# A change to a kernel

A Trainium2 kernel in raw Bass. Each change is traced through the code before it is run; then its result is given, and at the end why.

## The inputs

From the reference program:

~~~python
D_MODEL = 1024
BATCH = 1
SEQ = 1024
DEPTH = 2
DEC_BATCH = 8
DEC_SEQ = 8
PAST_LEN = 8192
PAGE_SIZE = 128
N_HEADS = 4
DQK = D_MODEL // (2 * N_HEADS)
DV = D_MODEL // N_HEADS
QK_WIDTH = N_HEADS * DQK
V_WIDTH = N_HEADS * DV
GATE_RANK = 16
GATE_TAU = 16.0
D_FF = -(-8 * D_MODEL // (3 * 256)) * 256
CHUNK = 64
EPS = 1e-6
FORGET_BIAS = 3.0
N_MLSTM = (DEPTH + 1) // 2
N_GLA = DEPTH // 2
MLSTM_IN = 2 * QK_WIDTH + 2 * V_WIDTH + 2 * N_HEADS
GLA_IN = 2 * QK_WIDTH + 2 * V_WIDTH + GATE_RANK
SPLIT_MAIN = [QK_WIDTH, 2 * QK_WIDTH, 2 * QK_WIDTH + V_WIDTH, 2 * QK_WIDTH + 2 * V_WIDTH]
kernel_name = "hybrid_mlstm_gla_decoder_step"
_drawn_inputs = setup_inputs
def setup_inputs(seed: int = 0) -> dict:
    key = jax.random.key(seed)
    ks = jax.random.split(key, 24)
    f32 = jnp.float32
    nrm = lambda k, shape, s: jax.random.normal(k, shape, f32) * s
    gain = lambda k, shape: 1.0 + nrm(k, shape, 0.05)
    return {
        "x_prompt": nrm(ks[0], (BATCH, SEQ, D_MODEL), 1.0),
        "x_sample": nrm(ks[1], (DEC_BATCH, DEC_SEQ, D_MODEL), 1.0),
        "state_mlstm_C": nrm(ks[2], (N_MLSTM, DEC_BATCH, N_HEADS, DQK, DV), 0.1),
        "state_mlstm_n": nrm(ks[3], (N_MLSTM, DEC_BATCH, N_HEADS, DQK), 0.5),
        "state_mlstm_m": nrm(ks[4], (N_MLSTM, DEC_BATCH, N_HEADS), 1.0),
        "state_gla_S": nrm(ks[5], (N_GLA, DEC_BATCH, N_HEADS, DQK, DV), 0.1),
        "g_pre_mix": gain(ks[6], (DEPTH, D_MODEL)),
        "g_post_mix": gain(ks[7], (DEPTH, D_MODEL)),
        "g_pre_ffn": gain(ks[8], (DEPTH, D_MODEL)),
        "g_post_ffn": gain(ks[9], (DEPTH, D_MODEL)),
        "w_in_mlstm": nrm(ks[10], (N_MLSTM, D_MODEL, MLSTM_IN), D_MODEL ** -0.5),
        "b_i_mlstm": nrm(ks[11], (N_MLSTM, N_HEADS), 0.1),
        "b_f_mlstm": FORGET_BIAS + nrm(ks[12], (N_MLSTM, N_HEADS), 0.5),
        "g_head_mlstm": gain(ks[13], (N_MLSTM, V_WIDTH)),
        "w_out_mlstm": nrm(ks[14], (N_MLSTM, V_WIDTH, D_MODEL), V_WIDTH ** -0.5),
        "w_in_gla": nrm(ks[15], (N_GLA, D_MODEL, GLA_IN), D_MODEL ** -0.5),
        "w_gate2_gla": nrm(ks[16], (N_GLA, GATE_RANK, QK_WIDTH), GATE_RANK ** -0.5),
        "b_gate_gla": nrm(ks[17], (N_GLA, QK_WIDTH), 0.1),
        "g_head_gla": gain(ks[18], (N_GLA, V_WIDTH)),
        "w_out_gla": nrm(ks[19], (N_GLA, V_WIDTH, D_MODEL), V_WIDTH ** -0.5),
        "w_ffn_gate": nrm(ks[20], (DEPTH, D_MODEL, D_FF), D_MODEL ** -0.5),
        "w_ffn_up": nrm(ks[21], (DEPTH, D_MODEL, D_FF), D_MODEL ** -0.5),
        "w_ffn_down": nrm(ks[22], (DEPTH, D_FF, D_MODEL), D_FF ** -0.5),
    }
def setup_inputs(seed=0):
    import zlib
    import numpy as np
    out = dict(_drawn_inputs(seed))
    spreads = {}
    factors = {}
    for name, (base, spread) in spreads.items():
        noise = np.random.default_rng([zlib.crc32(name.encode()), seed]).standard_normal(out[name].shape)
        drawn = base * np.exp(spread * noise) if base else spread * noise
        out[name] = __import__('jax').numpy.asarray(drawn.astype(out[name].dtype))
    for name, factor in factors.items():
        out[name] = (out[name] * factor).astype(out[name].dtype)
    return out
~~~

## The kernel

This version passes the check below. Parts that the changes do not touch are left out, as marked.

~~~python
from contextlib import ExitStack
import numpy as np
import concourse.bass as bass
from concourse import mybir
F32 = mybir.dt.float32
F32R = mybir.dt.float32r
U32 = mybir.dt.uint32
ALU = mybir.AluOpType
ACT = mybir.ActivationFunctionType
P = 128
D = 1024
KD = D // P
# ... lines 13 to 16 left out
L = 128
NC = SEQ // L
H = 4
DV = 256
# ... lines 21 to 45 left out
    def __init__(self, kind, layer, blk, i, j=0):
        self.kind, self.layer, self.blk, self.i, self.j = kind, layer, blk, i, j
# ... lines 48 to 67 left out
class Plan:
    def __init__(self):
        self.units = []
        self.at = {}
# ... lines 72 to 95 left out
        self.at[u.kind, u.layer, u.blk, u.i, u.j] = len(self.units)
# ... lines 97 to 109 left out
    def ffn(self, layer, blk):
        U = lambda kind, i, j=0: Unit(kind, layer, blk, i, j)
        out = [U("G", 0), U("U", 0), U("G", 1), U("U", 1)]
        for b in range(PAIRS - 1):
            if layer == 1 and blk == 1 and b < PAIRS - 2:
                gate = Seven("G")
                up = Seven("U", gate)
# ... lines 117 to 130 left out
        at, n = 0, 0
# ... lines 132 to 198 left out
    def tag(self, unit, *tag):
        self.units[unit].tags.append(tag)
def schedule(plan):
    at, units = plan.at, plan.units
# ... lines 203 to 330 left out
def mlstm(plan, blk, slots):
    tag = plan.tag
    chunks = [c for c in CHUNKS[blk] if c < NC]
    tag(slots[0][0] - (2 - blk), "mload", chunks[0])
    for c, (a, b, d, e) in zip(chunks, slots):
# ... lines 336 to 341 stand in the diff
    if blk:
        tag(e, "ma", NC)
# ... lines 344 to 346 left out
def gla(plan, blk, first, slots):
    tag = plan.tag
    tag(first, "lload", CHUNKS[blk][0])
    for c, u in zip(CHUNKS[blk], slots):
# ... lines 351 to 356 left out
        tag(u + 1, "l1" if c < NC else "l2", c)
        if c < NC:
            tag(u + 2, "l2", c)
            tag(u + 3, "lb", c)
            tag(u + 4, "le", c)
            if c + 1 in CHUNKS[blk]:
                tag(u + 5, "lvt", c + 1)
    if blk:
        return samples(plan, 1, u + 2, "le")
    return u + 5
def samples(plan, layer, u, last):
    tag = plan.tag
    tag(u - layer, "sp", layer, 0)
    at, ends = ((0, 1, 1, 2, 3, 3, 4, 4), (2, 5)) if layer else ((1, 2, 5, 6, 7, 8, 11, 12), (6, 12))
    for j in range(NB):
        tag(u + at[j], "ss", layer, j)
        if j % 4 == 3:
            tag(u + ends[j // 4], "sh", layer, j // 4)
# ... lines 375 to 412 left out
def wait(eng, sem, value):
    if value > 0:
        eng.wait_ge(sem, value)
# ... lines 416 to 419 left out
def memory(nc, ctx):
    g = Program()
    g.ps = ctx.enter_context(nc.psum_tensor("ps", [P, 8, 512], F32))
# ... lines 423 to 425 left out
    base = nc.sbuf_base - REGION
# ... lines 427 to 429 left out
    t_base = nc.sbuf_base
    g.HH[0] = sb("HH0", [P, KD, NT[0]], F32R)
    g.HL[0] = sb("HL0", [P, KD, NT[0]], F32R)
    t_end = nc.sbuf_base
    sb("t_end", [P, 4 * GW[1]])
    g.TH3 = nc.alloc_sbuf_tensor_at("t3_hi", [P, 4, GW[1]], F32R, offset=t_end)
    t_size = 4 * 4 * GW[1] * 4
    g.TH = nc.alloc_sbuf_tensor_at("t_hi", [P, 4, 4, GW[1]], F32R, offset=t_base)
    g.TL = nc.alloc_sbuf_tensor_at("t_lo", [P, 4, 4, GW[1]], F32R, offset=t_base + t_size)
    g.S2H = sb("s2_hi", [P, 512], F32R)
    g.S2L = sb("s2_lo", [P, 512], F32R)
    g.S1H = sb("s1_hi", [P, 512], F32R)
# ... lines 442 to 447 stand in the diff
    g.wlo = sb("w_lo", [P, NW, 1024], F32R)
# ... lines 449 to 455 stand in the diff
    g.avg = sb("avg", [P, P])
    g.avgr = sb("avg_r", [P, P], F32R)
# ... lines 458 to 476 left out
    at = {"n": 0, "m": 0, "l": 0}
    def piece(tag, name, shape, offset=None, dt=F32):
        size = -(-int(np.prod(shape[1:])) * 4 // 32) * 32
        if offset is None:
            offset = at[tag]
            at[tag] += size
        assert offset + size <= REGION, (tag, name, offset + size)
        return nc.alloc_sbuf_tensor_at(f"{tag}_{name}", shape, dt, offset=base + offset)
    n = g.n = Program()
    n.xs = piece("n", "xs", [P, KD, NT[1]])
    g.XR = nc.alloc_sbuf_tensor_at("xs_r", [P, KD, NT[1]], F32R, offset=base)
    g.TP = [nc.alloc_sbuf_tensor_at(f"t{i}_hi", [P, 4, GW[1]], F32R, offset=base + at["n"] + i * 16 * GW[1]) for i in range(3)]
    n.R = piece("n", "rstd", [P, NT[1]])
    n.acc = piece("n", "sum", [P, NT[1]])
    parts = at["n"]
    n.sq = piece("n", "sq", [P, 2, NT[1]])
    n.parts = piece("n", "sum_parts", [P, 2, NT[1]], parts, F32R)
    n.t = piece("n", "normed", [P, 2, NT[1]])
    g.SF = piece("n", "s2_s4", [P, 512])
    g.S4H = piece("n", "s4_hi", [P, 512], dt=F32R)
# ... lines 497 to 504 stand in the diff
    m.TT = piece("m", "y_gated", [P, KD, L])
    m.QB = piece("m", "q_batch", [P, 4, P])
    m.KB = piece("m", "k_batch", [TS, 4, P])
    m.CS = piece("m", "sample_state", [P, CRING, 2, DV + 1], at["m"])
    at["m"] += 4 * 2 * (DV + 1) * 4
    m.QK = piece("m", "qk", [P, 2 * H, L])
    vt = at["m"]
    m.VT = piece("m", "vt", [P, 8, L])
    m.AS = piece("m", "sample_scores", [TS, H, P], vt + 64)
    x = g.x = Program()
    x.QK = piece("l", "qkb", [P, 3 * H, L])
# ... lines 516 to 523 stand in the diff
    x.YN = piece("l", "y_normed", [P, H, DV])
    x.KD = piece("l", "k_decayed", [P, H, L], yn)
    levels = at["l"]
    x.XL = piece("l", "levels", [P, NLV, H, L])
    x.CS = piece("l", "sample_state", [P, CRING, 2, DV], levels)
    x.QB = piece("l", "q_batch", [P, 4, P], levels + 12288)
    x.KB = piece("l", "k_batch", [TS, 4, P], 0)
    x.AS = piece("l", "sample_scores", [TS, H, P], 2048)
# ... lines 532 to 536 left out
SEMS = (
# ... lines 538 to 543 left out
    "qk_landed", "vt_landed", "u_landed", "wi_landed", "o_landed", "zeroed", "values_landed", "column_turned", "column_copied", "s_ready", "k_turned", "v_turned",
    "masked", "decays", "q_ready", "k_ready", "scores", "k_copied", "v_copied", "num", "kv", "small", "sq_ready",
    "ln_ready", "est", "yn", "state_added", "y_turned", "y_gated", "y_hi", "y_lo",
# ... lines 547 to 553 stand in the diff
    units, norms = plan.units, plan.norms
    s = {name: nc.alloc_semaphore(name) for name in SEMS}
    for name, n in RINGS:
        s[name] = [nc.alloc_semaphore(f"{name}{j}") for j in range(n)]
    every = [x for v in s.values() for x in (v if isinstance(v, list) else [v])]
    ps = g.ps
    M0 = 4
# ... lines 561 to 586 left out
    def TURNS(layer, c):
        return 5 * layer + c - 3
# ... lines 589 to 593 left out
    def gate_part(u, n, low):
# ... lines 595 to 612 left out
    before = None
# ... lines 614 to 632 left out
    def unit(kind, layer, blk, i, j=0):
# ... lines 634 to 690 left out
    with nc.Block() as block:
        @block.sync
        def _(sp):
            def load(n):
                u = units[n]
                wait(sp, s["w_lo"], n - NW + 1)
                if n - NW in sevens:
                    sp.wait_ge(s["sums"], 4 * (sevens[n - NW].g + 1))
                cols = 512 if u.narrow else 1024
                sp.dma_start(g.wst[:, n % NW, 0:cols], weight(u)[:, 0:cols]).then_inc(s["w_landed"][n % NW], 16)
            def xload(n):
# ... lines 702 to 705 left out
                if n == 8:
                    sp.wait_ge(s["t_lo"], 8)
# ... lines 708 to 780 left out
            def m_qkv(c):
# ... lines 782 to 789 left out
                wait(sp, s["v_turned"], TURNS(0, c) - 1)
                sp.dma_start(g.m.VT[:, :, 0:n], g.PT[8:16, :, span(c)].rearrange("m p t -> p m t")
                             ).then_inc(s["vt_landed"], 16)
            def values(layer, c):
                V = (g.x if layer else g.m).V
                wait(sp, s["kv"], NC * layer + c)
                sp.dma_start(V[:, :, 0:DV], g.VD[layer, c].rearrange("t (h v) -> t h v", h=H)
                             ).then_inc(s["values_landed"], 16)
            def m_rows(c):
                n = SIZE(c)
                wait(sp, s["num"], c)
                sp.dma_start(g.m.A[:, :, 0:n], g.UW[0, :, span(c)].partition_broadcast(P)).then_inc(s["u_landed"], 16)
                sp.dma_start(g.m.QW[:, :, 0:n], g.UW[1, :, span(c)].partition_broadcast(P)).then_inc(s["wi_landed"], 16)
# ... lines 803 to 849 left out
            def lload(c):
                blk = BLOCK(c)
                region_free(1, blk)
                if blk:
                    sp.wait_ge(s["prod"], 5 * len(GROUPS))
# ... lines 855 to 858 left out
            def l_o(c):
                if c in (0, 4):
                    landed(1, BLOCK(c), 24)
                if c >= 4:
                    sp.wait_ge(s["v_turned"], TURNS(1, c))
                o_load(c, 1)
            def lb(c):
# ... lines 866 to 875 left out
            def state_out(layer):
                sp.wait_ge(s["state_added"], NC * (layer + 1))
                dst = a["S_prompt" if layer else "C_prompt"].rearrange("l b h d v -> (l b d) h v")
                sp.dma_start(dst, g.C[:, :, 0:DV]).then_inc(s["outs"], 16)
# ... lines 880 to 895 left out
            def le(c):
                if c == NC:
                    state_out(1)
            def l2(c):
                if c == NC:
                    l_o(c)
            def ss(layer, j):
                if j == 0 and layer:
                    sp.wait_ge(s["level_done"], 8 * NC + 4)
                elif j == 0:
                    sp.wait_ge(s["s_ready"], NC + 1)
                    sp.wait_ge(s["k_turned"], NC + 1)
                    sp.wait_ge(s["v_turned"], TURNS(0, NC))
# ... lines 909 to 918 left out
            def sh(layer, half):
# ... lines 920 to 958 left out
        def _(pe):
# ... lines 960 to 1091 left out
            def seven_first(z):
# ... lines 1093 to 1097 left out
                half_product(g.whi[:, a, 0:512], g.wlo[:, a, 0:512], quarter(HH, 0, 0), quarter(HL, 0, 0), X).then_inc(s["prod"], 1)
                pe.wait_ge(s["s_lo"], 3 * z.g + 1)
                if z.first_of:
                    pe.wait_ge(s["t_lo"], z.first_of)
                vacant(z.vacated[1])
                half_product(g.S2H, g.S2L, t_high(z, 2), t_low(z, 2), Y).then_inc(s["prod"], 1)
                pe.wait_ge(s["s_lo"], 3 * z.g + 2)
                vacant(z.vacated[2])
                half_product(g.S1H, g.S1L, t_high(z, 0), t_low(z, 0), Z).then_inc(s["prod"], 1)
                pe.wait_ge(s["w_lo"], z.n + 2)
                pe.wait_ge(s["left_dve"], z.u2)
                half_product(g.whi[:, b, 0:512], g.wlo[:, b, 0:512], t_high(z, 1), t_low(z, 1), Y, False
                             ).then_inc(s["prod"], 1)
            def seven_second(z):
# ... lines 1112 to 1120 left out
                pe.wait_ge(s["s_lo"], 3 * z.g + 3)
                pe.wait_ge(s["left_dve"], z.c22)
                half_product(g.S4H, g.S4L, quarter(HH, 1, 1), quarter(HL, 1, 1), Z, False).then_inc(s["prod"], 1)
# ... lines 1124 to 1182 left out
            def column():
                pe.wait_ge(s["rstd_steps"], 5)
                for c in range(4):
                    mm = pe.matmul(ps[:, M0 + 3, c:c + 1], g.Y[0][0:1, 6, c * L:(c + 1) * L], g.ones[0:1, 0:1],
                                   start=True, stop=True)
                mm.then_inc(s["column_turned"], 1)
            def mgates(blk, j):
# ... lines 1190 to 1203 left out
                pe.matmul(ps[:, M0 + 3, c0 * H:c1 * H], g.ones[0:H, :], g.DD[:, c0:c1, :].rearrange("p c h -> p (c h)"),
# ... lines 1205 to 1222 left out
            def v_turns(c, layer, VT):
                n = SIZE(c)
                pe.wait_ge(s["vt_landed"], 16 * TURNS(layer, c))
                wait(pe, s["y_gated"], 9 * layer + c)
# ... lines 1227 to 1250 stand in the diff
                if c < NC:
                    pe.wait_ge(s["yn"], NC * layer + c + 1)
                    pe.wait_ge(s["state_added"], NC * layer + c + 1)
# ... lines 1254 to 1310 left out
            def l1(c):
                level(c, 0)
                level(c, 1)
                pe.wait_ge(s["k_copied"], NC + 1 + c + 1)
                level(c, 2)
                level(c, 3)
            def l2(c):
                if c < 4:
                    wait(pe, s["y_gated"], 9 + c)
                else:
                    pe.wait_ge(s["v_copied"], TURNS(1, c))
                pe.wait_ge(s["k_copied"], NC + 1 + c + 1)
                for v in range(4, NLV):
                    level(c, v)
                if c < NC:
                    pe.wait_ge(s["merged"], 8 * c + 2)
# ... lines 1327 to 1345 stand in the diff
            def ss(layer, j):
                x = g.x if layer else g.m
# ... lines 1348 to 1350 left out
                if j == 0:
                    pe.wait_ge(s["spread"], layer + 1)
                    pe.wait_ge(s["q_ready"], (9 * layer + NC) + 1)
                    pe.wait_ge(s["v_copied"], TURNS(layer, NC))
                    pe.wait_ge(s["k_copied"], (9 * layer + NC) + 1)
                if j == NB // 2:
                    pe.wait_ge(s["half_yn"], 2 * layer + 1)
                if j == NB - 1 and not layer:
                    for i in range(H):
                        mm = pe.matmul(ps[:, M0, 288 + i * NB:288 + (i + 1) * NB], x.KW[0:TS, i, :], g.bmr[:, 0:NB],
                                       start=True, stop=True)
                    mm.then_inc(s["keys_summed"], 1)
                if j % 2 == 0:
                    for f in range(4):
                        t = slice(32 * f, 32 * f + 32)
                        pe.matmul(out[t, :], x.AS[0:TS, h, t], x.V[0:TS, h, :], start=True, stop=False,
# ... lines 1367 to 1381 left out
                for st in (2 * j, 2 * j + 1):
                    for e in range(2):
                        t = slice(32 * e, 32 * e + 32)
                        mm = pe.matmul(ps[:, M0 + 2 + e, DV * (st % 2):DV * (st % 2 + 1)], x.KB[t, st % 4, :],
                                       x.V[t, h, 0:DV], start=True, stop=True, tile_position=BY_ROWS[e])
# ... lines 1387 to 1399 left out
        def _(act):
# ... lines 1401 to 1405 left out
            def hi(n):
# ... lines 1407 to 1410 left out
                if u.second:
                    act.wait_ge(s["sums"], 4 * u.seven.g + 1)
                if u.narrow:
                    act.activation(gate_part(u, n, 0), gate_columns(u, n), ACT.Copy).then_inc(s["w_hi"], 1)
                    return
                act.activation(g.whi[:, n % NW, :], g.wst[:, n % NW, :], ACT.Copy).then_inc(s["w_hi"], 1)
# ... lines 1417 to 1422 left out
            def s2_s1_high(z):
                act.wait_ge(s["sums"], 4 * z.g + 2)
                wait(act, s["prod"], 5 * (z.g - 1) + 2)
                act.activation(g.S2H[:, :], g.SF[:, :], ACT.Copy).then_inc(s["s_hi"], 1)
                act.wait_ge(s["sums"], 4 * z.g + 3)
                wait(act, s["prod"], 5 * (z.g - 1) + 3)
                act.activation(g.S1H[:, :], g.S1[:, :], ACT.Copy).then_inc(s["s_hi"], 1)
            def s4_high(z):
                act.wait_ge(s["sums"], 4 * z.g + 4)
                wait(act, s["prod"], 5 * z.g)
                act.activation(g.S4H[:, :], g.SF[:, :], ACT.Copy).then_inc(s["s_hi"], 1)
            def first_copy(z):
                act.wait_ge(s["prod"], 5 * z.g + 1)
# ... lines 1436 to 1442 left out
                elif z.gated0:
                    act.wait_ge(s["gated"], z.gated0 - 1)
                act.activation(U3(z), ps[:, z.banks[0], 0:GW[1]], ACT.Copy).then_inc(s["left_act"], 1)
# ... lines 1446 to 1451 left out
            def proj_silu(z, j):
# ... lines 1453 to 1455 left out
                act.activation(E, E, ACT.Silu).then_inc(s["p_silu"], 1)
# ... lines 1457 to 1462 left out
            def second_silu(z):
                act.wait_ge(s["left_dve"], z.c21)
                act.activation(g.E[:, 1, :], g.E[:, 1, :], ACT.Silu).then_inc(s["silu"], 1)
                table["now"] = "silu"
            def third_silu(z):
                act.wait_ge(s["left_dve"], z.c12)
                act.activation(g.E[:, 0, GW[1]:], g.E[:, 0, GW[1]:], ACT.Silu).then_inc(s["silu"], 1)
                table["now"] = "silu"
            def hid_high(z):
                for j, c in enumerate((1, 0)):
                    act.wait_ge(s["left_dve"], z.c11)
                    act.wait_ge(s["gated"], z.gated0 + 2 + j)
                    act.activation(g.hh[:, c, :], g.E[:, c, :], ACT.Copy).then_inc(s["hid_hi_ready"], 1)
# ... lines 1476 to 1508 left out
            def t_half(norm, i):
                act.wait_ge(s["t_sum"], 4 * (norm - 5))
# ... lines 1511 to 1513 left out
                act.activation(out, quarter(g.n.xs, *T_PLACE[i]), ACT.Copy).then_inc(s["t_hi"], 1)
            def evict(n, u):
                b = u.blk
                if u.kind == "P":
# ... lines 1518 to 1525 left out
                    if u.part is not None:
                        for grp, (slot, stored) in zip(u.groups, u.places):
# ... lines 1528 to 1530 left out
                            act.activation(g.E[:, slot, 0:NT[0]], ps[:, grp.bank, :], ACT.Copy).then_inc(s["left_act"], 1)
# ... lines 1532 to 1547 left out
                elif u.kind == "W":
# ... lines 1549 to 1560 left out
                    act.activation(grouped(g.Y[b][:, u.i, :], b), bank(grp.bank, b), ACT.Copy).then_inc(s["left_act"], 1)
# ... lines 1562 to 1574 left out
                elif u.kind == "U":
                    act.wait_ge(s["left_dve"], u.groups[0].ev)
                    act.activation(g.hh[:, u.i % 2, 0:NT[b]], g.E[:, 2, 0:NT[b]], ACT.Copy).then_inc(s["hid_hi_ready"], 1)
# ... lines 1578 to 1601 left out
            def last():
# ... lines 1603 to 1613 left out
                for k, b0 in LAST_BANK.items():
                    act.wait_ge(s["x_met"], k + 1)
                    act.activation(grouped(g.n.xs[:, k, 0:NT[1]], 1), bank(b0, 1), ACT.Copy).then_inc(s["x_summed"], 1)
            def split(n, which):
                N = norms[n]
                i = N.sum1 if which else N.sum0
                if N.part[which] == 0:
                    act.wait_ge(s["consts_first"], 32)
                    act.activation(g.avgr[:, :], g.avg[:, :], ACT.Copy).then_inc(s["avg_ready"], 1)
                act.wait_ge(s["summed"], SUM(i, 8))
                act.activation(sum_part(N.blk, 0), g.n.acc[:, 0:NT[N.blk]], ACT.Copy).then_inc(s["sum_hi"], 1)
# ... lines 1625 to 1631 left out
            def pre(n, k0, k1):
                N = norms[n]
                b = N.blk
                for k in range(k0, k1):
                    act.wait_ge(s["normed"], SUM(N.pre0 - 1, k + 1))
                    act.activation(g.HH[b][:, k, :], normed(N, k), ACT.Copy).then_inc(s["norm_hi"], 1)
# ... lines 1638 to 1669 left out
            def ma(c):
# ... lines 1671 to 1675 left out
                for h in range(H):
                    ins = act.activation(m.A[0:n, h, 0:n], m.A[0:n, h, 0:n], ACT.Exp, bias=nat(c, 0, h))
                ins.then_inc(s["decays"], 1)
                act.wait_ge(s["k_turned"], c + 1)
                wait(act, s["kv"], c)
# ... lines 1681 to 1688 stand in the diff
                    return
                act.wait_ge(s["v_turned"], TURNS(layer, c))
                wait(act, s["kv"], NC * layer + c)
                act.activation(V[0:n, :, 0:DV], ps[0:n, M0:M0 + 2, :].rearrange("p b (h v) -> p (b h) v", h=2), ACT.Copy
                               ).then_inc(s["v_copied"], 1)
# ... lines 1694 to 1709 left out
            def y_high(c, layer):
# ... lines 1711 to 1715 left out
                act.activation(g.HH[b][:, :, AT(c):AT(c) + n], TT[:, :, 0:n], ACT.Copy).then_inc(s["y_hi"], 1)
# ... lines 1717 to 1739 left out
            def la1(c):
# ... lines 1741 to 1744 left out
                wait(act, s["num"], NC + c)
# ... lines 1746 to 1752 left out
                act.activation(x.QW[:, :, 0:n], B, ACT.Exp, scale=ITAU).then_inc(s["eb"], 1)
# ... lines 1754 to 1760 left out
            def la(c):
                x, n = g.x, SIZE(c)
                v_copy(c, 1, x.V)
                act.wait_ge(s["k_turned"], NC + 1 + c + 1)
# ... lines 1765 to 1770 stand in the diff
                for h in range(H):
                    ins = act.activation(x.YN[:, h, :], ps[:, M0 + h // 2, (h % 2) * DV:(h % 2 + 1) * DV], ACT.Square,
                                         accum_out=g.SM[:, 3, h:h + 1])
                ins.then_inc(s["sq_ready"], 1)
                rms(L, 0, H, s["sq_ready"], s["ln_ready"], s["est"], NC + c + 1)
            def le(c):
                y_high(c, 1)
            def sh(layer, half):
# ... lines 1779 to 1791 left out
                ins.then_inc(s["half_sq"], 1)
                rms(P, 2 * half, 2 * half + 2, s["half_sq"], s["half_ln"], s["half_est"], i + 1)
# ... lines 1794 to 1800 stand in the diff
                act.wait_ge(s["x_landed"][k], 16)
                act.activation(g.HH[0][:, k, :], g.n.xs[:, k, 0:NT[0]], ACT.Copy,
# ... lines 1803 to 1830 left out
        def _(dve):
            def lo(n):
                dve.wait_ge(s["w_hi"], n + 1)
                u = units[n]
                if u.narrow:
                    dve.tensor_tensor(gate_part(u, n, 1), gate_columns(u, n), gate_part(u, n, 0).bitcast(F32),
                                      ALU.subtract).then_inc(s["w_lo"], 1)
                    return
                dve.tensor_tensor(g.wlo[:, n % NW, :], g.wst[:, n % NW, :], g.whi[:, n % NW, :].bitcast(F32),
                                  ALU.subtract).then_inc(s["w_lo"], 1)
# ... lines 1841 to 1851 left out
            def summed(z, j):
                dve.wait_ge(s["sums"], 4 * z.g + j)
            def s3_s2(z):
# ... lines 1855 to 1857 left out
                dve.tensor_tensor(stage(n + 1, 0), stage(n, 0), stage(n + 1, 0), ALU.subtract).then_inc(s["sums"], 1)
                summed(z, 1)
                wait(dve, s["s_lo"], 3 * z.g)
                dve.tensor_tensor(g.SF[:, :], stage(n + 1, 1), stage(n + 1, 0), ALU.subtract).then_inc(s["sums"], 1)
            def s1_sum(z):
                summed(z, 2)
                wait(dve, s["prod"], 5 * (z.g - 1) + 3)
                dve.tensor_tensor(g.S1[:, :], g.SF[:, :], stage(z.n, 0), ALU.add).then_inc(s["sums"], 1)
            def s4_sum(z):
                summed(z, 3)
                dve.wait_ge(s["s_lo"], 3 * z.g + 1)
                dve.tensor_tensor(g.SF[:, :], stage(z.n, 1), g.SF[:, :], ALU.subtract).then_inc(s["sums"], 1)
            def s_low(z, j):
                dve.wait_ge(s["s_hi"], 3 * z.g + j + 1)
                hi, lo, full = ((g.S2H, g.S2L, g.SF), (g.S1H, g.S1L, g.S1), (g.S4H, g.S4L, g.SF))[j]
                dve.tensor_tensor(lo[:, :], full[:, :], hi[:, :].bitcast(F32), ALU.subtract).then_inc(s["s_lo"], 1)
            def add_to(out, bank, u):
                return dve.tensor_tensor(out, ps[:, bank, 0:GW[1]], u, ALU.add).then_inc(s["left_dve"], 1)
            def u2_sum(z):
                dve.wait_ge(s["prod"], 5 * z.g + 2)
# ... lines 1878 to 1882 left out
                else:
                    wait(dve, s["gated"], z.gated0)
# ... lines 1885 to 1889 left out
            def u3_c22(z):
                dve.wait_ge(s["prod"], 5 * z.g + 4)
# ... lines 1892 to 1895 left out
                wait(dve, s["gated"], z.gated0)
                add_to(g.UC[:, :] if z.kind == "U" else second_tile(z)[:, GW[1]:], z.banks[2], U3(z))
            def gain(z, j):
                v = z.a if j else z.b
                dve.wait_ge(s["p_silu"], z.opened0 + 1 + j)
# ... lines 1901 to 1913 left out
            def c12(z):
                dve.wait_ge(s["prod"], 5 * z.g + 5)
# ... lines 1916 to 1920 left out
            def gate(z):
                for E, up, silu, left in ((g.E[:, 1, GW[1]:], g.UC[:, :], 1, z.c22), (g.E[:, 1, 0:GW[1]], U3(z), 1, z.c21),
                                          (g.E[:, 0, GW[1]:], U2(z), 2, z.c12)):
                    dve.wait_ge(s["silu"], z.mate.silu0 + silu)
                    dve.wait_ge(s["left_dve"], left)
                    dve.tensor_tensor(E, up, E, ALU.mult).then_inc(s["gated"], 1)
# ... lines 1927 to 2000 left out
            def t_sum(norm, i):
# ... lines 2002 to 2004 left out
                wait(dve, s["t_sum"], 4 * (norm - 6) + i)
                x = g.n.xs
                dve.tensor_tensor(quarter(x, *out), quarter(x, *a), quarter(x, *b), ALU.subtract).then_inc(s["t_sum"], 1)
            def t_half(norm, i):
                dve.wait_ge(s["t_hi"], 4 * (norm - 6) + i + 1)
                x = quarter(g.n.xs, *T_PLACE[i])
                if norm == 7:
                    dve.tensor_tensor(g.TL[:, i], x, g.TH[:, i].bitcast(F32), ALU.subtract).then_inc(s["t_lo"], 1)
                    return
                high = g.TP[i] if i < 3 else g.TH3
                dve.tensor_tensor(quarter(g.XR, *T_PLACE[i]), x, high[:, :, :].bitcast(F32), ALU.subtract
                                  ).then_inc(s["t_lo"], 1)
            def evict(n, u):
# ... lines 2018 to 2050 left out
                elif u.kind == "U":
# ... lines 2052 to 2055 left out
                    if gate.seven:
                        dve.wait_ge(s["left_act"], gate.seven.c11)
                        dve.wait_ge(s["silu"], gate.seven.silu0 + 2 - u.i % 2)
# ... lines 2059 to 2064 left out
                    dve.tensor_tensor(g.hl[:, u.i % 2, 0:NT[b]], pr, g.hh[:, u.i % 2, 0:NT[b]].bitcast(F32),
                                      ALU.subtract).then_inc(s["hid_lo_ready"], 1)
# ... lines 2067 to 2090 left out
            def split(n, which):
                N = norms[n]
                dve.wait_ge(s["sum_hi"], N.part[which] + 1)
                dve.tensor_tensor(sum_part(N.blk, 1), g.n.acc[:, 0:NT[N.blk]], sum_part(N.blk, 0).bitcast(F32),
                                  ALU.subtract).then_inc(s["sum_lo"], 1)
# ... lines 2096 to 2148 left out
            def pre(n, k0, k1):
# ... lines 2150 to 2154 left out
                def low(k):
                    dve.wait_ge(s["norm_hi"], SUM(N.pre0, k + 1))
                    dve.tensor_tensor(g.HL[b][:, k, :], normed(N, k), g.HH[b][:, k, :].bitcast(F32),
                                      ALU.subtract).then_inc(s["norm_lo"], 1)
# ... lines 2159 to 2169 left out
            def mgates(blk, j):
# ... lines 2171 to 2215 left out
                elif j == 2:
# ... lines 2217 to 2220 left out
                    step(dve.tensor_tensor(U, T1, M, ALU.subtract))
                    step(dve.tensor_tensor(I, I, T1, ALU.subtract))
# ... lines 2223 to 2244 left out
                    if blk:
                        ins = dve.tensor_copy(g.NAT[0:TS, NC:NC + 1, 0:H], nat[0:TS, NC:NC + 1, 0:H])
                    ins.then_inc(s["nat_copied"], 1)
# ... lines 2248 to 2253 stand in the diff
                mask = g.mask if c < NC else g.mask8
                dve.wait_ge(s["u_landed"], 16 * (c + 1))
                dve.tensor_tensor(A, A, mask[:, :].unsqueeze(1).to_broadcast([n, H, n]), ALU.add).then_inc(s["masked"], 1)
                dve.wait_ge(s["wi_landed"], 16 * (c + 1))
                dve.wait_ge(s["qk_landed"], 16 * (c + 1))
                dve.tensor_tensor(m.QW[:, :, 0:n], m.QK[:, 0:H, 0:n], m.QW[:, :, 0:n], ALU.mult).then_inc(s["q_ready"], 1)
# ... lines 2260 to 2265 stand in the diff
                dve.wait_ge(sem, base + 1)
                dve.scalar_tensor_tensor(SM(1), SM(0), -1.0, SM(0), ALU.mult, ALU.max).then_inc(sem, 1)
                dve.wait_ge(sem, base + 2)
# ... lines 2269 to 2271 left out
            def mb(c):
                m = g.m
                dve.wait_ge(s["num"], c + 1)
# ... lines 2275 to 2291 left out
            def md(c):
                dve.wait_ge(s["kv"], c + 1)
                for h in range(H):
                    if c == 0:
                        ins = dve.tensor_copy(g.C[:, h, :], ps[:, M0 + h, 0:DV + 1])
                        continue
                    ins = dve.scalar_tensor_tensor(g.C[:, h, :], g.C[:, h, :], g.DEC[:, c, h:h + 1],
                                                   ps[:, M0 + h, 0:DV + 1], ALU.mult, ALU.add)
                ins.then_inc(s["state_added"], 1)
            def y_gate(c, layer):
# ... lines 2302 to 2314 left out
                dve.tensor_tensor(g.HL[b][:, :, AT(c):AT(c) + n], TT, g.HH[b][:, :, AT(c):AT(c) + n].bitcast(F32),
                                  ALU.subtract).then_inc(s["y_lo"], 1)
            def me(c):
                y_gate(c, 0)
            def lgate(blk, h):
# ... lines 2320 to 2327 left out
                dve.tensor_tensor(Y[:, 2, :], Y[:, 2, :], Y[:, 1, :], ALU.subtract).then_inc(s["b_summed"], 1)
# ... lines 2329 to 2338 left out
            def level_args(c, v0, v1):
                x, n = g.x, SIZE(c)
                B = x.QK[:, 2 * H:3 * H, 0:n]
                for v in range(v0, v1):
# ... lines 2343 to 2348 left out
                    dve.tensor_tensor(halves(X, w, 1), halves(B, w, 1), mid, ALU.subtract).then_inc(s["args"], 1)
# ... lines 2350 to 2360 left out
            def la1(c):
# ... lines 2362 to 2364 left out
                if c in (0, 4, NC):
                    wait(dve, s["num"], NC + c)
                    dve.memset(x.A[:, :, :], 0.0).then_inc(s["cleared"], 1)
# ... lines 2368 to 2378 left out
            def la2(c):
# ... lines 2380 to 2385 left out
                dve.tensor_tensor(x.QW[:, :, 0:n], x.QW[:, :, 0:n], q, ALU.mult).then_inc(s["q_ready"], 1)
# ... lines 2387 to 2390 left out
            def merge(c, v0, v1):
                x, n = g.x, SIZE(c)
                A = x.A[0:n, :, 0:n]
                for v in range(v0, v1):
# ... lines 2395 to 2399 left out
                    wait(dve, s["num"], NC + c)
                    wait(dve, s["merged"], i + v)
                    b, at = LEVEL_BANK[v]
                    if v < NLV:
# ... lines 2404 to 2406 left out
                        dve.copy_predicated(halves(A, w, 1), mask.unsqueeze(1).to_broadcast(shape),
                                            ps[0:n, M0 + b, at:at + H * m].rearrange("p (h b t) -> p h b t", h=H, t=w)
                                            ).then_inc(s["merged"], 1)
                    else:
                        mask = g.lmask[0:n, NLV * L // 2:NLV * L // 2 + n]
                        dve.copy_predicated(A, mask.unsqueeze(1).to_broadcast([n, H, n]),
                                            ps[0:n, M0 + b, 0:H * n].rearrange("p (h t) -> p h t", h=H)
                                            ).then_inc(s["merged"], 1)
# ... lines 2415 to 2423 stand in the diff
                for h in range(H):
                    if c == 0:
                        ins = dve.tensor_copy(g.C[:, h, 0:DV], ps[:, M0 + 2 + h // 2, (h % 2) * DV:(h % 2 + 1) * DV])
                        continue
                    ins = dve.scalar_tensor_tensor(g.C[:, h, 0:DV], g.C[:, h, 0:DV], g.EBL[:, c % 2, h:h + 1],
# ... lines 2429 to 2445 left out
            def le(c):
# ... lines 2447 to 2449 left out
            def prepare(layer, j):
                x = g.x if layer else g.m
                if j == 0:
                    wait(dve, s["q_ready"], 9 * layer + NC + 1)
                    wait(dve, s["k_copied"], 9 * layer + NC + 1)
                    wait(dve, s["v_turned"], TURNS(layer, NC))
                    wait(dve, s["merged"] if layer else s["scores"], 8 * NC + 4 if layer else NC + 1)
# ... lines 2457 to 2459 left out
                    dve.tensor_copy(x.AS[:, :, :].rearrange("p h (f u) -> p h f u", f=4)[:, :, :, 0:16],
                                    x.A[0:TS, :, 0:TS].rearrange("p h (f u) -> p h f u", f=4)).then_inc(s["spread"], 1)
                for st in (2 * j, 2 * j + 1):
# ... lines 2463 to 2470 left out
                    dve.tensor_copy(x.QB[:, st % 4, :].rearrange("p (e u) -> p e u", e=2)[:, :, at:at + DS],
                                    batches(x.QW[:, h, 0:TS], r)).then_inc(s["qb"], 1)
# ... lines 2473 to 2476 left out
            def ss(layer, j):
                x = g.x if layer else g.m
                if j + 1 < NB:
                    prepare(layer, j + 1)
# ... lines 2481 to 2491 left out
            def sh(layer, half):
# ... lines 2493 to 2497 left out
                else:
# ... lines 2499 to 2503 left out
                    if half:
                        dve.wait_ge(s["state_added"], NC)
                        dve.tensor_copy(g.NS[:, NB * H:].unsqueeze(2), g.C[:, :, DV:DV + 1]).then_inc(s["n_saved"], 1)
# ... lines 2507 to 2514 left out
                                            None, ALU.mult)
                ins.then_inc(s["half_yn"], 1)
# ... lines 2517 to 2523 stand in the diff
            for k in range(KD):
                dve.wait_ge(s["x_landed"][k], 16)
                dve.wait_ge(s["norm_hi"], k + 1)
                j = norms[0].pre + k
                dve.scalar_tensor_tensor(g.HL[0][:, k, :], g.n.xs[:, k, 0:NT[0]], g.vec[:, j:j + 1],
                                         g.HH[0][:, k, :].bitcast(F32), ALU.mult, ALU.subtract).then_inc(s["norm_lo"], 1)
# ... lines 2530 to 2581 left out
    after = np.where(s <= l, 0.0, NEG).astype(f)
# ... lines 2583 to 2605 left out
        for at, part in copies(gates):
# ... lines 2607 to 2655 left out
~~~

## The check

Each version is built for the chip and then run in the instruction-level simulator with its race detector on. The run must end, and the outputs must be finite and agree with the reference within bounds. A version can fail by a data race, a semaphore race, a deadlock, NaN or inf, wrong values, a read of memory that it has not written, or a refusal by the build. The simulator fills memory that was never written with NaN and refuses most reads of bytes that still belong to an earlier tile. The race detector takes semaphore waits and drains, with what follows from them, as order. Queue order serves between TensorE's matmuls and transposes, except in the row-tile case below; on another engine it does not order a compute instruction's write after an earlier compute instruction's read, whatever the distance. It also counts as data races, when nothing orders them, two engines on one PSUM bank and 32-partition quadrant, reads included; two matmuls from different row tiles of one tiling mode into one bank and quadrant; and two Pool instructions in which different Q7 cores both read or both write the same 16 partitions, the cores being counted from each operand's start partition. A wait on an engine's compute instruction covers its earlier compute instructions. Most reads of SBUF or PSUM bytes last written under another tensor's name are refused, padding included.

## Change 1, to the kernel above

~~~diff
--- before.py
+++ after.py
@@ -336,6 +336,7 @@
         tag(a, "ma", c)
         if blk:
             tag(a + blk, "mv", c)
+        tag(a + 1, "mp", c)
         tag(b, "mb", c)
         tag(d, "md", c)
         tag(e, "me", c)
@@ -442,6 +443,9 @@
     s1 = nc.sbuf_base
     g.S1 = sb("s1", [P, 512])
     g.S1L = nc.alloc_sbuf_tensor_at("s1_lo", [P, 512], F32R, offset=s1)
+    g.VH = nc.alloc_sbuf_tensor_at("v_hi", [P, H, DV + 2], F32R, offset=s1 - 3 * 2048)
+    g.KH = nc.alloc_sbuf_tensor_at("k_hi", [P, H, P], F32R, offset=t_end)
+    g.AH = nc.alloc_sbuf_tensor_at("scores_hi", [P, H, L], F32R, offset=t_end + 2048)
     g.Y = [sb(f"Y{b}", [P, KD, NT[b]]) for b in range(2)]
     g.wst = sb("w_stage", [P, NW, 1024])
     g.whi = sb("w_hi", [P, NW, 1024], F32R)
@@ -449,7 +453,9 @@
     g.hh = sb("hid_hi", [P, 2, NT[1]], F32R)
     g.hl = sb("hid_lo", [P, 2, NT[1]], F32R)
     g.E = sb("evicted", [P, 3, NT[1]])
+    up = nc.sbuf_base
     g.UP = sb("proj_sums", [P, 2, GW[1]])
+    g.AL = nc.alloc_sbuf_tensor_at("scores_lo", [P, H, L], F32R, offset=up)
     g.C = sb("state", [P, H, DV + 1])
     g.ident = sb("ident", [P, P])
     g.ones = sb("ones", [P, P])
@@ -497,8 +503,12 @@
     g.S4L = piece("n", "s4_lo", [P, 512], dt=F32R)
     g.UC = piece("n", "up_corner", [P, GW[1]])
     m = g.m = Program()
+    v = at["m"]
     m.V = piece("m", "v_one", [P, H, DV + 1])
+    m.VL = piece("m", "v_lo", [P, H, DV + 1], v, F32R)
+    k = at["m"]
     m.KW = piece("m", "k_weighted", [P, H, P])
+    m.KL = piece("m", "k_lo", [P, H, P], k, F32R)
     m.QW = piece("m", "q_weighted", [P, H, L])
     m.A = piece("m", "scores", [P, H, L])
     m.YN = piece("m", "y_normed", [P, H, DV])
@@ -516,8 +526,12 @@
     vt = at["l"]
     x.VT = piece("l", "vt", [P, 8, L])
     x.TT = piece("l", "y_gated", [P, KD, L], vt)
+    v = at["l"]
     x.V = piece("l", "v", [P, H, DV])
+    x.VL = piece("l", "v_lo", [P, H, DV], v, F32R)
+    k = at["l"]
     x.KW = piece("l", "k", [P, H, P])
+    x.KL = piece("l", "k_lo", [P, H, P], k, F32R)
     x.QW = piece("l", "q_decayed", [P, H, L])
     x.A = piece("l", "scores", [P, H, L])
     yn = at["l"]
@@ -547,7 +561,7 @@
     "args", "level_exp", "level_ready", "level_done", "merged", "eb", "kd_arg", "kd_exp", "kd_ready", "cleared",
     "n_ready", "spread", "qb_zeroed", "qb", "kb", "b_inter", "b_state", "b_added", "n_saved", "keys_summed", "half_yn", "half_sq", "half_ln", "half_est",
     "half_small", "outs", "y_stored",
-    "sums", "s_hi", "s_lo", "t_sum", "t_hi", "t_lo", "prod", "silu", "gated", "p_silu",
+    "sums", "s_hi", "s_lo", "t_sum", "t_hi", "t_lo", "prod", "silu", "gated", "p_silu", "kva_hi", "kva_lo",
 )
 RINGS = (("w_landed", NW), ("x_landed", KD), ("stored", 3), ("c_landed", CRING), ("c_stored", CRING))
 def program(nc, g, plan, a):
@@ -1227,24 +1241,24 @@
                 for j in range(8):
                     mm = pe.transpose(ps[0:n, M0 + j // 4, (j % 4) * P:(j % 4 + 1) * P], VT[:, j, 0:n], g.ident[:, :])
                 mm.then_inc(s["v_turned"], 1)
+            def three(out, high, low, vh, vl, stop=True):
+                pe.matmul(out, low, vh, start=True, stop=False)
+                pe.matmul(out[:, 0:DV], high, vl, start=False, stop=False)
+                return pe.matmul(out, high, vh, start=False, stop=stop)
             def mb(c):
                 pe.wait_ge(s["zeroed"], 1 + BLOCK(c))
-                pe.wait_ge(s["k_copied"], c + 1)
-                if c < 4:
-                    pe.wait_ge(s["values_landed"], 16 * (c + 1))
-                else:
-                    pe.wait_ge(s["v_copied"], TURNS(0, c))
                 pe.wait_ge(s["q_ready"], c + 1)
-                pe.wait_ge(s["scores"], c + 1)
+                pe.wait_ge(s["kva_lo"], 3 * c + 3)
                 for h in range(H):
+                    mm = three(ps[:, M0 + h, 0:DV + 2], g.AH[:, h, :], g.AL[:, h, :], g.VH[:, h, :], g.m.VL[:, h, 0:DV],
+                               c == 0)
                     if c:
-                        pe.matmul(ps[:, M0 + h, 0:DV + 1], g.m.QW[:, h, :], g.C[:, h, :], start=True, stop=False)
-                    mm = pe.matmul(ps[:, M0 + h, 0:DV + 1], g.m.A[:, h, :], g.m.V[:, h, :], start=c == 0, stop=True)
+                        mm = pe.matmul(ps[:, M0 + h, 0:DV + 1], g.m.QW[:, h, :], g.C[:, h, :], start=False, stop=True)
                 mm.then_inc(s["num"], 1)
             def md(c):
                 pe.wait_ge(s["yn"], c + 1)
                 for h in range(H):
-                    mm = pe.matmul(ps[:, M0 + h, 0:DV + 1], g.m.KW[:, h, :], g.m.V[:, h, :], start=True, stop=True)
+                    mm = three(ps[:, M0 + h, 0:DV + 2], g.KH[:, h, :], g.m.KL[:, h, :], g.VH[:, h, :], g.m.VL[:, h, 0:DV])
                 mm.then_inc(s["kv"], 1)
             def y_turns(c, layer):
                 YN = (g.x if layer else g.m).YN
@@ -1327,19 +1341,17 @@
                 level(c, NLV)
             def lb(c):
                 x = g.x
-                if c < 4:
-                    pe.wait_ge(s["values_landed"], 16 * (4 + c + 1))
-                pe.wait_ge(s["merged"], 8 * c + 8)
                 pe.wait_ge(s["q_ready"], NC + 1 + c + 1)
+                pe.wait_ge(s["kva_lo"], 3 * (NC + c) + 3)
                 for h in range(H):
                     out = ps[:, M0 + h // 2, (h % 2) * DV:(h % 2 + 1) * DV]
+                    mm = three(out, g.AH[:, h, :], g.AL[:, h, :], g.VH[:, h, 0:DV], x.VL[:, h, :], c == 0)
                     if c:
-                        pe.matmul(out, x.QW[:, h, :], g.C[:, h, 0:DV], start=True, stop=False)
-                    mm = pe.matmul(out, x.A[:, h, :], x.V[:, h, :], start=c == 0, stop=True)
+                        mm = pe.matmul(out, x.QW[:, h, :], g.C[:, h, 0:DV], start=False, stop=True)
                 mm.then_inc(s["num"], 1)
                 for h in range(H):
-                    mm = pe.matmul(ps[:, M0 + 2 + h // 2, (h % 2) * DV:(h % 2 + 1) * DV], x.KW[:, h, :], x.V[:, h, :],
-                                   start=True, stop=True)
+                    mm = three(ps[:, M0 + 2 + h // 2, (h % 2) * DV:(h % 2 + 1) * DV], g.KH[:, h, :], x.KL[:, h, :],
+                               g.VH[:, h, 0:DV], x.VL[:, h, :])
                 mm.then_inc(s["kv"], 1)
             def le(c):
                 y_turns(c, 1)
@@ -1681,8 +1693,38 @@
                 for h in range(H):
                     ins = act.activation(m.KW[0:n, h, :], heads(2)[0:n, h, :], ACT.Copy, scale=nat(c, 2, h))
                 ins.then_inc(s["k_copied"], 1)
+                if c < NC:
+                    k_high(c, 0)
+            def k_high(c, layer):
+                act.wait_ge(s["k_copied"], (NC + 1) * layer + c + 1)
+                wait(act, s["kv"], NC * layer + c)
+                act.activation(g.KH[:, :, :], (g.x if layer else g.m).KW[:, :, :], ACT.Copy).then_inc(s["kva_hi"], 1)
+            def v_high(c, layer):
+                if c < 4:
+                    act.wait_ge(s["values_landed"], 16 * (4 * layer + c + 1))
+                else:
+                    act.wait_ge(s["v_copied"], TURNS(layer, c))
+                wait(act, s["kv"], NC * layer + c)
+                act.activation(g.VH[:, :, 0:DV], (g.x if layer else g.m).V[:, :, 0:DV], ACT.Copy).then_inc(s["kva_hi"], 1)
+            def a_high(c, layer):
+                if layer:
+                    act.wait_ge(s["merged"], 8 * c + 8)
+                else:
+                    act.wait_ge(s["scores"], c + 1)
+                wait(act, s["num"], NC * layer + c)
+                act.activation(g.AH[:, :, :], (g.x if layer else g.m).A[:, :, :], ACT.Copy).then_inc(s["kva_hi"], 1)
+            def mp(c):
+                if c < 4:
+                    v_high(c, 0)
+                a_high(c, 0)
+            def l1(c):
+                if c < NC:
+                    k_high(c, 1)
+                    v_high(c, 1)
             def mv(c):
                 v_copy(c, 0, g.m.V)
+                if c < NC:
+                    v_high(c, 0)
             def v_copy(c, layer, V):
                 n = SIZE(c)
                 if c < 4:
@@ -1765,6 +1807,7 @@
                 act.activation(x.KW[0:n, :, :], heads(2)[0:n], ACT.Copy).then_inc(s["k_copied"], 1)
             def lb(c):
                 x = g.x
+                a_high(c, 1)
                 exps()
                 act.wait_ge(s["num"], NC + c + 1)
                 wait(act, s["y_turned"], NC + 1 + c)
@@ -1794,7 +1837,7 @@
             steps = {"last": last, "sumx": sumx, "split": split, "rstd": rstd, "post": post, "pre": pre, "tq": t_half,
                      "mg1": mgates, "mg3": mgates, "mg4": mgates,
                      "ma": ma, "mv": mv, "mb": mb, "me": me, "lg": lgate, "la0": la0, "la1": la1, "la2": la2, "la": la,
-                     "lb": lb, "le": le, "sh": sh}
+                     "lb": lb, "le": le, "sh": sh, "mp": mp, "l1": l1}
             hi(0)
             act.wait_ge(s["vec_landed"], 16)
             for k in range(KD):
@@ -2248,6 +2291,8 @@
             def ma(c):
                 n = SIZE(c)
                 m = g.m
+                if c == 0:
+                    dve.tensor_copy(g.VH[:, :, DV:DV + 2], g.ones[:, 0:2 * H].rearrange("p (h o) -> p h o", o=2))
                 if c in (0, 4):
                     dve.memset(m.V[:, :, DV:DV + 1], 1.0).then_inc(s["zeroed"], 1)
                 A = m.A[0:n, :, 0:n]
@@ -2260,6 +2305,22 @@
                 dve.wait_ge(s["s_ready"], c + 1)
                 dve.wait_ge(s["decays"], c + 1)
                 dve.tensor_tensor(A, heads(3, n)[0:n], A, ALU.mult).then_inc(s["scores"], 1)
+            def kv_low(c, layer):
+                x, i = g.x if layer else g.m, 3 * (NC * layer + c)
+                dve.wait_ge(s["kva_hi"], i + 1)
+                dve.tensor_tensor(x.KL[:, :, :], x.KW[:, :, :], g.KH[:, :, :].bitcast(F32), ALU.subtract
+                                  ).then_inc(s["kva_lo"], 1)
+                dve.wait_ge(s["kva_hi"], i + 2)
+                dve.tensor_tensor(x.VL[:, :, 0:DV], x.V[:, :, 0:DV], g.VH[:, :, 0:DV].bitcast(F32), ALU.subtract
+                                  ).then_inc(s["kva_lo"], 1)
+            def a_low(c, layer):
+                x = g.x if layer else g.m
+                dve.wait_ge(s["kva_hi"], 3 * (NC * layer + c) + 3)
+                dve.tensor_tensor(g.AL[:, :, :], x.A[:, :, :], g.AH[:, :, :].bitcast(F32), ALU.subtract
+                                  ).then_inc(s["kva_lo"], 1)
+            def mp(c):
+                kv_low(c, 0)
+                a_low(c, 0)
             def denominator(n, c, den, h0, h1, sem, base):
                 SM = lambda r: g.SM[0:n, r, h0:h1]
                 dve.tensor_copy(SM(0), den).then_inc(sem, 1)
@@ -2415,9 +2476,12 @@
             def l1(c):
                 merge(c, 0, 4)
             def l2(c):
+                if c < NC:
+                    kv_low(c, 1)
                 merge(c, 4, NLV + 1)
             def lb(c):
                 x = g.x
+                a_low(c, 1)
                 dve.wait_ge(s["kv"], NC + c + 1)
                 if c == 0:
                     dve.wait_ge(s["outs"], 32)
@@ -2517,7 +2581,7 @@
             steps = {"last": last, "column": column, "sumx": sumx, "split": split, "rstd": rstd, "rstd_steps": rstd, "post": post, "pre": pre, "tsum": t_sum, "tq": t_half,
                      "mg1": mgates, "mg2": mgates, "mg3": mgates,
                      "mg4": mgates, "ma": ma, "mb": mb, "md": md, "me": me, "lg": lgate, "la0": la0, "la1": la1, "la2": la2, "la3": la3,
-                     "l1": l1, "l2": l2, "lb": lb, "le": le, "sp": prepare, "ss": ss, "sh": sh}
+                     "l1": l1, "l2": l2, "lb": lb, "le": le, "sp": prepare, "ss": ss, "sh": sh, "mp": mp}
             dve.memset(g.C[:, 0:2, 0:DV], 0.0).then_inc(s["blank"], 1)
             lo(0)
             dve.wait_ge(s["vec_landed"], 16)
~~~

### Trace

1. The hunks, in order.
- Plan: new tag "mp" at unit a+1 for every prompt chunk.
- Memory: `g.VH` [P,4,258] F32R at s1−6144; `g.KH` at t_end; `g.AH` at t_end+2048; `g.AL` over `g.UP`.
- Pieces: `m.VL`, `m.KL`, `x.VL`, `x.KL`, F32R names over V and KW.
- Semaphores `kva_hi`, `kva_lo`.
- TensorE `three`, `mb`, `md`, `lb`: three F32R matmuls a head; outputs of 258 columns in banks 4..7; waits replaced by `kva_lo`.
- ScalarE: `k_high`, `v_high`, `a_high`, steps `mp`, `l1`.
- VectorE: ones into `VH[:, :, 256:258]` at c == 0; `kv_low`, `a_low`, step `mp`.

2. Do the aliases fit? VH needs 4·258·4 = 4128 bytes. S2H, S2L and S1H are 2048 bytes each and precede s1, so VH starts at S2H, covers S2H and S2L and the first 32 bytes of S1H. KH and AH take 2048 each from t_end, under `TH3`, whose size is 16·GW[1]; AL takes 2048 under UP, of size 8·GW[1]. GW[1] is left out; both fit for GW[1] ≥ 256. No new space is claimed.

3. Do the counts of `kva_hi` agree? Layer 0, c = 0: ScalarE `ma` gives K (1), `mp` gives V (2) and A (3). c = 4..7: `ma` K, `mv` V, `mp` A, with "mv" tagged before "mp" on unit a+1. c = NC adds nothing, and "mp" is tagged only for c < NC. Layer 0 ends at 24. Layer 1, c = 0: `l1` gives 25 and 26, `lb` gives 27; "l1" is tagged only for c < NC. VectorE waits for i+1, i+2, i+3 with i = 3(8·layer + c): 1, 2, 3 at first, 46, 47, 48 at last. TensorE waits `kva_lo >= 3c+3` and `3(NC+c)+3`. Each semaphore has one incrementing engine, so no wait is ambiguous.

4. Are the removed waits still covered? `mb` lost `k_copied`, `values_landed`/`v_copied` and `scores`; `lb` lost `values_landed` and `merged`. Each now stands in `k_high`, `v_high` or `a_high`, and the chain kva_hi, kva_lo, TensorE carries it. The count 16(4·layer + c + 1) matches the removed 16(4 + c + 1) for layer 1. The overwrites of KH and VH wait `kv >= NC·layer + c`, that of AH waits `num`; AL is written after `a_high`, hence after `num`. Covered.

5. Can the new waits form a cycle? ScalarE `v_high(c, 1)` in `l1` waits `values_landed`, and `values` waits only `kv`; where SyncE issues it is left out. VectorE `l2` opens with `kv_low`, which needs ScalarE `l1` of the unit before. ScalarE `lb` waits `merged >= 8c+8`, produced in VectorE `l2` one unit earlier. Every printed wait points backwards in unit order.

6. PSUM flags. In `mb` each head owns bank 4+h: `start=True` on low·vh over 258 columns, then accumulation on 256, 258 and 257 columns; 258 ≤ 512. In `lb` two heads share a bank: head 0 finishes its group before head 1's `start=True` clears the bits. The Trainium skill, PSUM — Partial Sum Buffer, states that the first-matmul flag clears bits and keeps data, and that matmuls complete in program order. Head 0's sum survives. Column 256 receives (AL + AH)·1 plus QW·n, the denominator as before.

7. In-place low halves. `x.VL = x.V − VH` writes the bytes of V under the name `v_lo`. For c ≥ 1 `values` or `v_copy` rewrites columns 0:256 under V's name before `v_high` reads. Column 256 of `m.V` is no longer read by `mb`. KW is rewritten by `ma` or `la` each chunk. For c = NC the samples write V and KW over 0:TS and read those rows. The names hold.

8. Who writes the ones columns of VH before each read? The only writer is the copy under `if c == 0`, while the memset beside it runs under `if c in (0, 4)`, once a block: `mb` waits `zeroed >= 1 + BLOCK(c)`. `v_high` writes columns 0:256 only. The ones lie at bytes 1024..1032 (head 0) and 2056..2064, 3088..3096, 4120..4128, that is inside S2H, S2L, S2L and S1H. Chunks 0..3 read them under `v_hi`. Chunks 4..7 belong to block 1 and read the same eight bytes a head in `three(... g.VH[:, h, :] ...)`. The question is whether a Seven runs between chunk 0 and chunk 7 of layer 0: `s2_s1_high` writes all of S2H and S1H, `s_low` all of S2L. The printed plan builds Sevens for `layer == 1 and blk == 1` in the FFN. `proj_silu`, `gain`, `t_half` with norms 6 and 7, and `TURNS`-like counts `4 * (norm - 6)` place the other Sevens at norm 6 or later, the block-1 projection of layer 1. On those lines no Seven runs in layer 0, and the ones survive to chunk 7. Layer 1 reads `VH[:, h, 0:DV]` only.

9. Does layer 1 collide with the Sevens? Norm 6 puts `TP[0..2]` and `TH3` up as high halves: `high = g.TP[i] if i < 3 else g.TH3`, read by `half_product` through `t_high`. TH3 lies at t_end, under KH and AH. The projection Sevens also use S2H, S2L, S1H (under VH) and `proj_sums` (under AL). The plan interleaves one block's mixer tags with weight units of the other: `gla(plan, blk, first, slots)` hangs chunks on `slots`. GLA block 0, chunks 0..3, then runs beside weight units of block 1. `lload` waits `prod >= 5 * len(GROUPS)` only `if blk`: block 1's GLA follows the projection Sevens, block 0's carries no such wait. `k_high`, `v_high`, `a_high` and `a_low` wait on none of `prod`, `s_lo`, `t_lo`, `p_silu`; `s2_s1_high` and `t_half` wait on `prod`, `sums`, `t_sum`, not on `kv` or `num`. Against this: the separate `TP`/`XR` tiles lie in the shared region at `base`, where the "l" pieces also lie, so the projection Sevens cannot overlap any GLA chunk. With TP in the region, the Sevens fall between GLA block 0 and block 1, after `region_free`-type waits whose lines are left out. For block 1 the `prod` wait reaches ScalarE through the loads, and the FFN Sevens follow norm 7, after the mixer. The collision closes.

10. Legality of operands. F32R outputs from ScalarE Copy and VectorE `tensor_tensor` match the other splits; all F32R matmuls have even widths, 258 and 256. `tensor_copy` into F32R columns from `g.ones` has a 4-byte output in SBUF. On an fp32 matmul joining an F32R group, the Trainium skill does not say.

11. Neighbours of the new VectorE copy. It has no wait and no increment. It reads `g.ones`, loaded long before; it writes bytes untouched until then. The following memset increments `zeroed`, `mb` waits on it, and a wait covers earlier instructions. Its bytes are disjoint from `v_high`'s. `a_low` reads `x.A` after `a_high`, which waited on the last merge; the next write of A waits `num`, which follows `kva_lo`.

12. Weighing. No fault follows from the printed lines. The dropped low·low term is of second order. The riskiest new accesses are VH, KH, AH and AL over the Seven buffers in layer 1, closed for block 1 by `sp.wait_ge(s["prod"], 5 * len(GROUPS))` for VH, KH and AH (for AL over `proj_sums`, likely, by waits among the left-out lines) and for block 0, likely, by the Sevens falling after GLA block 0; next come the ones columns written once. Should either fail, a data race or a read under another name comes first. The forecast is a pass.

Verdict before the run: it passes the check (chance of passing: 57 in 100).

### Result

The version passed the check. It also gave the right result on a Trainium2 chip.

## Why change 1 passed

A near version read memory that it had not written, or went out of bounds:

~~~text
RuntimeError: Attempt to read data for sbuf tensor l_scores_93 (id: 93) accessed memory that's potentially conflicting with
  - l_scores_lo_94 (line 488, 
~~~

From that version to this one:

~~~diff
--- before.py
+++ after.py
@@ -454,5 +454,7 @@
     g.hl = sb("hid_lo", [P, 2, NT[1]], F32R)
     g.E = sb("evicted", [P, 3, NT[1]])
+    up = nc.sbuf_base
     g.UP = sb("proj_sums", [P, 2, GW[1]])
+    g.AL = nc.alloc_sbuf_tensor_at("scores_lo", [P, H, L], F32R, offset=up)
     g.C = sb("state", [P, H, DV + 1])
     g.ident = sb("ident", [P, P])
@@ -509,7 +511,5 @@
     m.KL = piece("m", "k_lo", [P, H, P], k, F32R)
     m.QW = piece("m", "q_weighted", [P, H, L])
-    scores = at["m"]
     m.A = piece("m", "scores", [P, H, L])
-    m.AL = piece("m", "scores_lo", [P, H, L], scores, F32R)
     m.YN = piece("m", "y_normed", [P, H, DV])
     m.TT = piece("m", "y_gated", [P, KD, L])
@@ -534,7 +534,5 @@
     x.KL = piece("l", "k_lo", [P, H, P], k, F32R)
     x.QW = piece("l", "q_decayed", [P, H, L])
-    scores = at["l"]
     x.A = piece("l", "scores", [P, H, L])
-    x.AL = piece("l", "scores_lo", [P, H, L], scores, F32R)
     yn = at["l"]
     x.YN = piece("l", "y_normed", [P, H, DV])
@@ -1253,5 +1251,5 @@
                 pe.wait_ge(s["kva_lo"], 3 * c + 3)
                 for h in range(H):
-                    mm = three(ps[:, M0 + h, 0:DV + 2], g.AH[:, h, :], g.m.AL[:, h, :], g.VH[:, h, :], g.m.VL[:, h, 0:DV],
+                    mm = three(ps[:, M0 + h, 0:DV + 2], g.AH[:, h, :], g.AL[:, h, :], g.VH[:, h, :], g.m.VL[:, h, 0:DV],
                                c == 0)
                     if c:
@@ -1348,5 +1346,5 @@
                 for h in range(H):
                     out = ps[:, M0 + h // 2, (h % 2) * DV:(h % 2 + 1) * DV]
-                    mm = three(out, g.AH[:, h, :], x.AL[:, h, :], g.VH[:, h, 0:DV], x.VL[:, h, :], c == 0)
+                    mm = three(out, g.AH[:, h, :], g.AL[:, h, :], g.VH[:, h, 0:DV], x.VL[:, h, :], c == 0)
                     if c:
                         mm = pe.matmul(out, x.QW[:, h, :], g.C[:, h, 0:DV], start=False, stop=True)
@@ -2319,5 +2317,5 @@
                 x = g.x if layer else g.m
                 dve.wait_ge(s["kva_hi"], 3 * (NC * layer + c) + 3)
-                dve.tensor_tensor(x.AL[:, :, :], x.A[:, :, :], g.AH[:, :, :].bitcast(F32), ALU.subtract
+                dve.tensor_tensor(g.AL[:, :, :], x.A[:, :, :], g.AH[:, :, :].bitcast(F32), ALU.subtract
                                   ).then_inc(s["kva_lo"], 1)
             def mp(c):
~~~

The change splits K, V and the scores into high and low halves. The tightest place is where the low half of the scores is stored. The check refuses most reads of bytes last written under another tensor's name, a rule from the check's own statement.

K and V may take their low halves in place, because `la`, `ma`, `values` and `v_copy` rewrite the rows read next under the original names. GLA's `x.A` is different: it is cleared only under `if c in (0, 4, NC)`, and `merge` updates it through `copy_predicated`, so cleared entries carry over between chunks.

The near version declared `x.AL` at `x.A`'s offset. `a_low` wrote all of those bytes as `l_scores_lo`, and the next chunk read `l_scores`: the pair in the message. The instruction is not printed; likely `a_high(1, 1)`. A masked entry cleared to 0.0 has low half 0.0, so values on a chip might have survived (not run).

The passing version places `g.AL` at `offset=up`, over `proj_sums`, and `a_low` writes there. `x.A` keeps its name. The overwrite of `g.AL` is ordered by `a_high`'s wait on `num`, carried through `kva_hi`.

The trace in hindsight. The forecast was right, but the trace missed the deciding place: step 7 tested names for V and KW only, and no step asked why AL lies over `proj_sums` instead of over `x.A`, cleared only for c in (0, 4, NC).

Step 2's "both fit for GW[1] ≥ 256" holds when recounted: KH and AH need 4096 ≤ 16·GW[1], and AL needs 2048 ≤ 8·GW[1], so 256 each. Step 1 is loose in "outputs of 258 columns": those of `lb` have 256. Step 5's "Every printed wait points backwards in unit order" is false to the letter: in `mp` and `lb`, VectorE's `a_low` waits on ScalarE's `a_high` of the same unit. That makes no cycle, since `a_high` waits only on the merges or scores and on the `num` of the chunk before. 

Steps 5, 8 and 9 rested on left-out lines: where SyncE issues `values`, where the Sevens run, what `region_free` waits on. The pass settles these for the simulated run, with the ones surviving to chunk 7 and the fp32 matmul in an F32R group of step 10.

To carry over. When a derived value is written in place under a second tensor name, check that every byte later read under the first name is rewritten first; a buffer that is not cleared for every chunk and is filled by `copy_predicated` is not, and needs separate storage for the derived value.
